# A change to a kernel

A Trainium2 kernel in raw Bass. Each change is traced through the code before it is run; then its result is given, and at the end why.

## The inputs

From the reference program:

~~~python
D_MODEL = 2048
BATCH = 1
SEQ = 256
DEPTH = 2
CHUNK = 64
N_A_LAYERS = DEPTH // 2
N_B_LAYERS = DEPTH - N_A_LAYERS
POOL_WINDOWS = (2, 4, 8, 16)
N_POOL_GROUPS = len(POOL_WINDOWS)
POOL_GROUP = D_MODEL // N_POOL_GROUPS
N_HEADS = 8
HEAD_DIM = D_MODEL // (2 * N_HEADS)
V_HEAD_DIM = 2 * HEAD_DIM
ROT_DIM = HEAD_DIM // 4
ROPE_THETA = 500000.0
D_FF = 4 * D_MODEL
Q_BLOCK = 128
EPS = 1e-6
kernel_name = "yoco_pool_diffattn_encoder"
_drawn_inputs = setup_inputs
def setup_inputs(seed: int = 0) -> dict:
    key = jax.random.key(seed)
    ks = jax.random.split(key, 16)
    f32 = jnp.float32
    nrm = lambda k, shape: jax.random.normal(k, shape, f32)
    x = nrm(ks[0], (BATCH, SEQ, D_MODEL))
    mix_norm = 1.0 + 0.02 * nrm(ks[1], (DEPTH, D_MODEL))
    mlp_norm = 1.0 + 0.02 * nrm(ks[2], (DEPTH, D_MODEL))
    pool_w = nrm(ks[3], (N_A_LAYERS, N_POOL_GROUPS, POOL_GROUP, POOL_GROUP)) * POOL_GROUP ** -0.5
    pool_scale = 1.0 + 0.02 * nrm(ks[4], (N_A_LAYERS, D_MODEL))
    kv_norm = 1.0 + 0.02 * nrm(ks[5], (D_MODEL,))
    w_kv = nrm(ks[6], (D_MODEL, 2 * D_MODEL)) * D_MODEL ** -0.5
    w_q = nrm(ks[7], (N_B_LAYERS, D_MODEL, D_MODEL)) * D_MODEL ** -0.5
    lam = 0.1 * nrm(ks[8], (N_B_LAYERS, 4, HEAD_DIM))
    subln = 1.0 + 0.02 * nrm(ks[9], (N_B_LAYERS, V_HEAD_DIM))
    w_o = nrm(ks[10], (N_B_LAYERS, D_MODEL, D_MODEL)) * D_MODEL ** -0.5
    w_mlp_in = nrm(ks[11], (DEPTH, D_MODEL, D_FF)) * D_MODEL ** -0.5
    w_mlp_out = nrm(ks[12], (DEPTH, D_FF, D_MODEL)) * D_FF ** -0.5
    final_norm = 1.0 + 0.02 * nrm(ks[13], (D_MODEL,))
    return {"x": x, "mix_norm": mix_norm, "mlp_norm": mlp_norm, "pool_w": pool_w,
            "pool_scale": pool_scale, "kv_norm": kv_norm, "w_kv": w_kv, "w_q": w_q,
            "lam": lam, "subln": subln, "w_o": w_o, "w_mlp_in": w_mlp_in,
            "w_mlp_out": w_mlp_out, "final_norm": final_norm}
def setup_inputs(seed=0):
    import zlib
    import numpy as np
    out = dict(_drawn_inputs(seed))
    spreads = {}
    factors = {'mix_norm': 3.575,
     'mlp_norm': 2.721,
     'pool_scale': 3.861,
     'kv_norm': 6.576,
     'subln': 7.792,
     'final_norm': 2.789}
    for name, (base, spread) in spreads.items():
        noise = np.random.default_rng([zlib.crc32(name.encode()), seed]).standard_normal(out[name].shape)
        drawn = base * np.exp(spread * noise) if base else spread * noise
        out[name] = __import__('jax').numpy.asarray(drawn.astype(out[name].dtype))
    for name, factor in factors.items():
        out[name] = (out[name] * factor).astype(out[name].dtype)
    return out
~~~

## The kernel

This version passes the check below. Parts that the changes do not touch are left out, as marked.

~~~python
import math
from contextlib import ExitStack
import numpy as np
import concourse.bass as bass
from concourse import mybir
F32 = mybir.dt.float32
F32R = mybir.dt.float32r
ACT = mybir.ActivationFunctionType
ALU = mybir.AluOpType
AX = mybir.AxisListType
P = 128
D = 2048
SEQ = 256
TB = SEQ // P
FF = 4 * D
SW = 512
NG = D // SW
HALVES = 2 * NG
RAW = 4
HEADS = 8
HD = 128
VD = 256
PAIRS = HEADS // 2
ROT = HD // 4
CHUNK = 64
WINDOWS = (2, 4, 8, 16)
REACH = P + max(WINDOWS)
EPS = 1e-6
SM_SCALE = HD ** -0.5
LAM_INIT = 0.8 - 0.6 * math.exp(-0.3 * 1)
MASKED = -3.0e38
NJ = FF // SW
S_POOL = 0
S_MLP = (1, 1 + 2 * NJ + 3 * PAIRS + PAIRS)
S_KV = 1 + 2 * NJ
S_Q = S_KV + 2 * PAIRS
S_O = S_Q + PAIRS
STRIPS = S_MLP[1] + 2 * NJ
H_POOL = 0
H_MLP = (NG, NG + NG * NJ + NG * PAIRS)
H_O = NG + NG * NJ
R_H = {0: 0, 1: NG + NJ}
R_U = {0: NG}
R_K = R_H[1] + NG
ATT = []
# ... lines 46 to 50 left out
R_ATT = {what: R_K + PAIRS + n for n, what in enumerate(ATT)}
R_H[2] = R_K + PAIRS + len(ATT)
R_U[1] = R_H[2] + NG
X_H = {0: 0, 1: NG + NJ}
X_U = {0: NG}
X_O = X_H[1] + NG
X_H[2] = X_O + PAIRS
X_U[1] = X_H[2] + NG
C_IDENT, C_MASK, C_COS, C_SIN = 0, P, P + 384, P + 384 + TB * 4 * ROT
C_END = C_SIN + TB * 4 * ROT
C_BAND, C_COUNT = 0, 4 * 384
C_POOL_END = C_COUNT + 4 * SEQ
DVE_PIECES = [(0, slice(0, D // 2)), (0, slice(D // 2, D)), (1, slice(D // 2, D))]
ACT_PIECES = [(1, slice(0, D // 2))]
G_MIX, G_MLP, G_KV, G_SUB, G_ROWS = 0, 32, 64, 80, 82
def shape_constants():
    keep = np.zeros((P, C_END), np.float32)
    keep[:, C_IDENT:C_IDENT + P] = np.eye(P, dtype=np.float32)
# ... lines 69 to 78 left out
    for at, tab in ((C_COS, cc), (C_SIN, ss)):
        full = np.broadcast_to(tab, (TB, P, 4, ROT)).transpose(1, 0, 2, 3)
        keep[:, at:at + TB * 4 * ROT] = full.reshape(P, -1).astype(np.float32)
    pool = np.zeros((P, C_POOL_END), np.float32)
    t = np.arange(SEQ)[:, None]
    s = np.arange(SEQ)[None, :]
    for g, w in enumerate(WINDOWS):
        count = np.minimum(np.arange(SEQ) + 1, w)
        band = ((t <= s) & (t > s - w)).astype(np.float32) - np.diag(count).astype(np.float32)
        pool[:, C_BAND + g * 384:C_BAND + g * 384 + 256] = band[:P]
        pool[:, C_BAND + g * 384 + 256:C_BAND + (g + 1) * 384] = band[P:, P:]
        pool[:, C_COUNT + g * SEQ:C_COUNT + (g + 1) * SEQ] = (np.float32(1) / count.astype(np.float32))[None]
    return keep, pool
def trunk(nc, x, mix_norm, mlp_norm, pool_w, pool_scale, kv_norm, w_kv, w_q, lam, subln, w_o,
          w_mlp_in, w_mlp_out, final_norm, keep_consts, pool_consts, out):
    with ExitStack() as ctx:
        def sb(name, shape, dt=F32, scope=ctx):
            return scope.enter_context(nc.sbuf_tensor(name, shape, dt))
        def sem(name):
            return ctx.enter_context(nc.semaphore(name))
        h = sb("h", [P, TB, D])
        keep = sb("keep", [P, C_END])
        gain = sb("gain", [P, G_ROWS])
        sub_gain = sb("sub_gain", [P, 2])
        ssq = sb("ssq", [P, 5, TB, NG])
        ssum = sb("ssum", [P, 5, TB])
        mean = sb("mean", [P, 5, TB])
        rms = sb("rms", [P, 5, TB])
# ... lines 107 to 118 left out
        raw = sb("raw", [P, RAW, 2, SW])
        w_hi = sb("w_hi", [P, HALVES, 2, SW], F32R)
        w_lo = sb("w_lo", [P, HALVES, 2, SW], F32R)
# ... lines 122 to 133 left out
        scratch = sb("scratch", [P, 10752])
        def place(at, *shape):
            n = int(np.prod(shape))
            ap = scratch[:, at:at + n]
            if len(shape) == 2:
                ap = ap.rearrange("p (a b) -> p a b", b=shape[1])
            if len(shape) == 3:
                ap = ap.rearrange("p (a b c) -> p a b c", b=shape[1], c=shape[2])
            return ap
        x_norm = place(0, TB, D)
        pool_keep = place(4096, C_POOL_END)
        scale_row = place(4096 + C_POOL_END, D)
        scaled = place(4096 + C_POOL_END + D + 512, TB, SW)
        gain_rows = place(4096 + C_POOL_END + D + 512, P)
        relu = place(0, TB, SW)
        hidden = place(1024, TB, SW)
        junk = place(2048, TB, SW)
# ... lines 151 to 156 left out
        rope_b = place(9472, TB, 4, ROT)
        o_n = place(9728, TB, SW)
        psum = [ctx.enter_context(nc.psum_tensor(f"bank{i}", [P, 512], F32)) for i in range(8)]
        X = psum[0:2]
        PAIR = (psum[2:4], psum[4:6])
        T = psum[6:8]
        x_landed = [sem(f"x_landed{tb}") for tb in range(TB)]
        x_squared = sem("x_squared")
        keep_landed = sem("keep_landed")
        pool_landed = sem("pool_landed")
        scale_landed = sem("scale_landed")
        gains_landed = sem("gains_landed")
        lam_landed = sem("lam_landed")
        final_landed = sem("final_landed")
        raw_landed = [sem(f"raw_landed{i}") for i in range(RAW)]
        hi_ready = sem("hi_ready")
        lo_ready = sem("lo_ready")
# ... lines 174 to 178 left out
        ssq_done = sem("ssq_done")
        sum_done = sem("sum_done")
        mean_done = sem("mean_done")
        rms_done = sem("rms_done")
        half_set = sem("half_set")
        gains_turned = sem("gains_turned")
        gains_ready = sem("gains_ready")
        x_normed = sem("x_normed")
        band_done = sem("band_done")
        pooled_done = sem("pooled_done")
        pooled_hi = sem("pooled_hi")
        pooled_lo = sem("pooled_lo")
        scaled_done = sem("scaled_done")
        relu_done = sem("relu_done")
        hidden_done = sem("hidden_done")
        kq_out = sem("kq_out")
# ... lines 195 to 217 left out
        result_act = sem("result_act")
        stored = sem("stored")
        def a_tile(kt):
            return (a_hi0[:, kt, :], a_lo0[:, kt, :]) if kt < 8 else (a_hi1[:, kt - 8, :], a_lo1[:, kt - 8, :])
        def b_tile(kt):
            return b_hi[:, kt, :], b_lo[:, kt, :]
        def by_block(ap):
            return ap.rearrange("p (b t) -> p b t", b=TB)
        def pooled(kt):
            return x_norm[:, :, kt * P:(kt + 1) * P]
        def o_tile(t, c):
            return a_tile(4 * t + c) if t < 2 else b_tile(4 * (t - 2) + c)
        U_FIRST, U_LAST = 8, 12
        block = ctx.enter_context(nc.Block())
        @block.sync
        def _(sp):
            def load_strip(s, source, first=False):
                for n in range(HALVES):
                    if not (first and n < RAW):
                        sp.wait_ge(lo_ready, s * HALVES + n - RAW + 1)
                    sp.dma_start(raw[:, n % RAW], source(n // 2, n % 2)).then_inc(raw_landed[n % RAW], 16)
            in_view = w_mlp_in.rearrange("l (c p) n -> l p c n", p=P)
            out_view = w_mlp_out.rearrange("l (c p) n -> l p c n", p=P)
# ... lines 241 to 244 left out
            def in_rows(view, col):
                return lambda g, hf: view[:, 4 * g + 2 * hf:4 * g + 2 * hf + 2, bass.ds(col, SW)]
            def out_rows(view, j):
                return lambda g, hf: view[:, bass.ds(4 * j + 2 * hf, 2), SW * g:SW * (g + 1)]
            def load_mlp(layer):
                s0 = S_MLP[layer]
                load_strip(s0, in_rows(in_view[layer], 0))
                load_strip(s0 + 1, in_rows(in_view[layer], SW))
                with nc.sync.Fori(1, NJ - 1) as j:
                    load_strip(s0 + 2 * j, out_rows(out_view[layer], j - 1))
                    load_strip(s0 + 2 * j + 1, in_rows(in_view[layer], (j + 1) * SW))
                load_strip(s0 + 2 * NJ - 2, out_rows(out_view[layer], NJ - 2))
                load_strip(s0 + 2 * NJ - 1, out_rows(out_view[layer], NJ - 1))
            for tb in range(TB):
                sp.dma_start(h[:, tb, :], x[0, tb * P:(tb + 1) * P, :]).then_inc(x_landed[tb], 16)
            sp.dma_start(keep[:], keep_consts).then_inc(keep_landed, 16)
            sp.dma_start(pool_keep, pool_consts).then_inc(pool_landed, 16)
            load_strip(S_POOL, lambda g, hf: pool_view[0, g][:, 2 * hf:2 * hf + 2, :], first=True)
            load_mlp(0)
            with nc.sync.Fori(0, PAIRS) as j:
                load_strip(S_KV + 2 * j, in_rows(kv_view, j * SW))
                load_strip(S_KV + 2 * j + 1, in_rows(kv_view, j * SW + D))
            with nc.sync.Fori(0, PAIRS) as t:
                load_strip(S_Q + t, in_rows(q_view[0], t * SW))
            with nc.sync.Fori(0, PAIRS) as t:
                load_strip(S_O + t, out_rows(o_view[0], t))
            sp.wait_ge(o_done, 2 * PAIRS)
            sp.dma_start(final_row, final_norm.partition_broadcast(P)).then_inc(final_landed, 16)
            load_mlp(1)
            for i, (tb, cols) in enumerate(DVE_PIECES):
                sp.wait_ge(result_dve, i + 1)
                sp.dma_start(out[0, tb * P:(tb + 1) * P, cols], result[:, tb, cols]).then_inc(stored, 16)
            sp.wait_ge(stored, 16 * (len(DVE_PIECES) + len(ACT_PIECES)))
        @block.gpsimd
        def _(pool):
            nc.gpsimd.memset(neg_half[:], -0.5).then_inc(half_set, 1)
            pool.wait_ge(half_set, 1)
            def inv_rms(k):
                pool.wait_ge(mean_done, k + 1)
                nc.gpsimd.tensor_tensor(rms[:, k, :], mean[:, k, :], neg_half[:, 0:TB], ALU.pow).then_inc(rms_done, 1)
            for k in range(3):
                inv_rms(k)
            for t in range(PAIRS):
                pool.wait_ge(o_mean_done, t + 1)
                nc.gpsimd.tensor_tensor(o_rms[:, t, :], o_mean[:, t, :], neg_half[:], ALU.pow).then_inc(o_rms_done, 1)
            for k in range(3, 5):
                inv_rms(k)
        @block.scalar
        def _(act):
            def split(s, g, first=False):
                for n in (2 * g, 2 * g + 1):
                    act.wait_ge(raw_landed[n % RAW], 16 * (2 * s + n // RAW + 1))
                    if not first:
                        act.wait_ge(pe_done, (s - 1) * HALVES + n + 1)
                    nc.scalar.activation(w_hi[:, n], raw[:, n % RAW], ACT.Copy).then_inc(hi_ready, 1)
            def h_squares(k, n, count):
                act.wait_ge(h_added, count)
                for tb in range(TB):
                    done = 1 + (k - 1) * TB * NG + n * TB + tb
                    if n > 0:
                        act.wait_ge(ssq_done, done - 1)
                    nc.scalar.activation(junk[:, tb] if k > 1 else x_norm[:, tb, n * SW:(n + 1) * SW],
                                         h[:, tb, n * SW:(n + 1) * SW], ACT.Square,
                                         accum_out=ssq[:, k, tb, n:n + 1]).then_inc(ssq_done, 1)
            def h_hi(k, n):
                if k == 0 and n == 0:
                    act.wait_ge(gains_ready, 1)
                for b in range(2):
                    act.wait_ge(t_ready, 2 * (R_H[k] + n) + b + 1)
                    for c in (2 * b, 2 * b + 1):
                        src = T[b][:, (c % 2) * SEQ:(c % 2 + 1) * SEQ]
                        kt = 4 * n + c
                        if k == 1:
                            nc.scalar.activation(b_tile(kt)[0], src, ACT.Copy, scale=gain[:, G_MIX + 16 + kt:G_MIX + 17 + kt])
                            col = G_KV + kt
                        else:
                            col = G_MLP + (16 if k == 2 else 0) + kt
                        last = nc.scalar.activation(a_tile(kt)[0], src, ACT.Copy, scale=gain[:, col:col + 1])
                    last.then_inc(t_hi, 1)
            def u_hi(j, layer, at):
                for b in range(2):
                    act.wait_ge(t_ready, 2 * (j + R_U[layer]) + b + 1)
                    nc.scalar.activation(b_hi[:, at + 2 * b:at + 2 * b + 2, :], T[b][:].rearrange("p (c t) -> p c t", c=2),
                                         ACT.Copy).then_inc(t_hi, 1)
            def u_relu(j, layer, s, banks):
                act.wait_ge(pe_done, s * HALVES + HALVES)
                for tb in range(TB):
                    nc.scalar.activation(relu[:, tb], banks[tb][:], ACT.Relu,
                                         scale=rms[:, 2 * layer + 1, tb:tb + 1]).then_inc(relu_done, 1)
            def mlp(layer):
                s0, k = S_MLP[layer], 2 * layer
                for g in range(NG):
                    if g == 3:
                        act.wait_ge(rms_done, k + 2)
                        u_relu(0, layer, s0, PAIR[0])
                    split(s0 + 1, g)
                    if g < 2:
                        h_hi(k, g + 2)
                for g in range(NG):
                    if g == 3:
                        act.wait_ge(hidden_done, TB * (NJ * layer + 1))
                        u_relu(1, layer, s0 + 1, X)
                    split(s0 + 2, g)
                    if g == 1:
                        u_hi(0, layer, U_FIRST)
                with nc.scalar.Fori(1, NJ - 1) as j:
                    for g in range(NG):
                        split(s0 + 2 * j + 1, g)
                    for g in range(NG):
                        if g == 3:
                            act.wait_ge(hidden_done, (j + NJ * layer + 1) * TB)
                            u_relu(j + 1, layer, s0 + 2 * j + 1, X)
                        split(s0 + 2 * j + 2, g)
                        if g == 1:
                            u_hi(j, layer, U_FIRST)
                for g in range(NG):
                    split(s0 + 2 * NJ - 1, g)
                    if g == 1:
                        u_hi(NJ - 1, layer, U_LAST)
                for g in range(NG):
                    if layer == 0:
                        split(s0 + 2 * NJ, g)
                    h_squares(k + 2, g, H_MLP[layer] + NG * (NJ - 1) + g + 1)
                    if layer == 0 and g >= 2:
                        h_hi(1, g - 2)
            act.dma_start(gain_rows[G_MIX:G_MIX + 32, :], mix_norm.rearrange("l (k p) -> (l k) p", p=P)).then_inc(gains_landed, 16)
            act.dma_start(gain_rows[G_MLP:G_MLP + 32, :], mlp_norm.rearrange("l (k p) -> (l k) p", p=P)).then_inc(gains_landed, 16)
            act.dma_start(gain_rows[G_KV:G_KV + 16, :], kv_norm.rearrange("(k p) -> k p", p=P)).then_inc(gains_landed, 16)
            act.dma_start(gain_rows[G_SUB:G_SUB + 2, :], subln.rearrange("l (k p) -> (l k) p", p=P)).then_inc(gains_landed, 16)
            act.wait_ge(x_landed[0], 16)
            nc.scalar.activation(x_norm[:, 0, :], h[:, 0, :], ACT.Square, accum_out=ssq[:, 0, 0, 0:1]).then_inc(ssq_done, 1)
            act.dma_start(scale_row, pool_scale.rearrange("l d -> (l d)").partition_broadcast(P)).then_inc(scale_landed, 16)
            act.wait_ge(rms_done, 1)
            for n in range(NG):
                for tb in range(TB):
                    cols = slice(n * SW, (n + 1) * SW)
                    nc.scalar.activation(x_norm[:, tb, cols], h[:, tb, cols], ACT.Copy,
                                         scale=rms[:, 0, tb:tb + 1]).then_inc(x_normed, 1)
                if n == 1:
                    split(0, 0, first=True)
            def pooled_to_hi(n):
                for c in range(4):
                    act.wait_ge(pooled_done, 4 * n + c + 1)
                    nc.scalar.activation(by_block(b_tile(4 * n + c)[0]), pooled(4 * n + c), ACT.Copy).then_inc(pooled_hi, 1)
            pooled_to_hi(0)
            split(0, 1, first=True)
            pooled_to_hi(1)
            split(0, 2, first=True)
            split(0, 3, first=True)
            for g in range(NG):
                if g + 2 < NG:
                    pooled_to_hi(g + 2)
                split(1, g)
                h_squares(1, g, H_POOL + g + 1)
                if g >= 2:
                    h_hi(0, g - 2)
            mlp(0)
            def kq_copy(i, s, r):
                act.wait_ge(pe_done, s * HALVES + HALVES)
                act.wait_ge(t_ready, r)
                for tb in range(TB):
                    nc.scalar.activation(kq[:, tb], PAIR[i][tb][:], ACT.Copy, scale=rms[:, 2, tb:tb + 1]).then_inc(kq_out, 1)
            for g in range(NG):
                if g == 3:
                    act.wait_ge(rms_done, 3)
                    kq_copy(0, S_KV, 2 * R_K)
                split(S_KV + 1, g)
# ... lines 412 to 430 left out
            for t in range(2 * PAIRS):
                s = S_Q + t
                for g in range(NG):
# ... lines 434 to 451 left out
                    if g == 1 and 0 <= t - 3 < PAIRS:
                        for b in range(2):
                            act.wait_ge(t_ready, 2 * R_ATT[("o", t - 3)] + b + 1)
                            for c in (2 * b, 2 * b + 1):
                                last = nc.scalar.activation(o_tile(t - 3, c)[0], T[b][:, (c % 2) * SEQ:(c % 2 + 1) * SEQ],
                                                            ACT.Copy, scale=sub_gain[:, c % 2:c % 2 + 1])
                            last.then_inc(t_hi, 1)
                    if g == 1 and 0 <= t - 1 < PAIRS:
                        exps(t - 1, (0, 1))
# ... lines 461 to 464 left out
            mlp(1)
            act.wait_ge(rms_done, 5)
            act.wait_ge(gained, NG)
            for i, (tb, cols) in enumerate(ACT_PIECES):
                nc.scalar.activation(result[:, tb, cols], result[:, tb, cols], ACT.Copy, scale=rms[:, 4, tb:tb + 1]).then_inc(result_act, 1)
                act.wait_ge(result_act, i + 1)
                act.dma_start(out[0, tb * P:(tb + 1) * P, cols], result[:, tb, cols]).then_inc(stored, 16)
        @block.vector
        def _(dve):
            def split(s, g):
                for n in (2 * g, 2 * g + 1):
                    dve.wait_ge(hi_ready, s * HALVES + n + 1)
                    nc.vector.tensor_tensor(w_lo[:, n], raw[:, n % RAW], w_hi[:, n].bitcast(F32), ALU.subtract).then_inc(lo_ready, 1)
            def norm_mean(k):
                dve.wait_ge(ssq_done, 1 + k * TB * NG)
                if k:
                    nc.vector.tensor_reduce(ssum[:, k, :], ssq[:, k], AX.X, ALU.add).then_inc(sum_done, 1)
                    dve.wait_ge(sum_done, k)
                src = ssum[:, k, :] if k else ssq[:, 0, :, 0]
                nc.vector.tensor_scalar(mean[:, k, :], src, 1.0 / D, EPS, ALU.mult, ALU.add).then_inc(mean_done, 1)
            def h_lo(k, n):
                for b in range(2):
                    dve.wait_ge(t_hi, 2 * (X_H[k] + n) + b + 1)
                    for c in (2 * b, 2 * b + 1):
                        src = T[b][:, (c % 2) * SEQ:(c % 2 + 1) * SEQ]
                        kt = 4 * n + c
                        if k == 1:
                            hi, lo = b_tile(kt)
                            nc.vector.scalar_tensor_tensor(lo, src, gain[:, G_MIX + 16 + kt:G_MIX + 17 + kt], hi.bitcast(F32),
                                                           ALU.mult, ALU.subtract)
                            col = G_KV + kt
                        else:
                            col = G_MLP + (16 if k == 2 else 0) + kt
                        hi, lo = a_tile(kt)
                        last = nc.vector.scalar_tensor_tensor(lo, src, gain[:, col:col + 1], hi.bitcast(F32), ALU.mult, ALU.subtract)
                    last.then_inc(t_taken, 1)
            def u_lo(j, layer, at):
                for b in range(2):
                    dve.wait_ge(t_hi, 2 * (j + X_U[layer]) + b + 1)
                    tiles = slice(at + 2 * b, at + 2 * b + 2)
                    nc.vector.tensor_tensor(b_lo[:, tiles, :], T[b][:].rearrange("p (c t) -> p c t", c=2),
                                            b_hi[:, tiles, :].bitcast(F32), ALU.subtract).then_inc(t_taken, 1)
            def u_square(j, layer, banks):
                for tb in range(TB):
                    dve.wait_ge(relu_done, (j + NJ * layer) * TB + tb + 1)
                    nc.vector.scalar_tensor_tensor(hidden[:, tb], banks[tb][:], rms[:, 2 * layer + 1, tb:tb + 1], relu[:, tb],
                                                   ALU.mult, ALU.mult).then_inc(hidden_done, 1)
            def h_add(s, g):
                dve.wait_ge(pe_done, s * HALVES + 2 * g + 2)
                cols = slice(g * SW, (g + 1) * SW)
                for tb in range(TB):
                    last = nc.vector.tensor_tensor(h[:, tb, cols], PAIR[g % 2][tb][:], h[:, tb, cols], ALU.add)
                last.then_inc(h_added, 1)
            def mlp(layer):
                s0, k = S_MLP[layer], 2 * layer
                for g in range(NG):
                    if g == 3:
                        dve.wait_ge(rms_done, k + 2)
                        u_square(0, layer, PAIR[0])
                    split(s0 + 1, g)
                    if g < 2:
                        h_lo(k, g + 2)
                for g in range(NG):
                    if g == 3:
                        u_square(1, layer, X)
                    split(s0 + 2, g)
                    if g == 1:
                        u_lo(0, layer, U_FIRST)
                with nc.vector.Fori(1, NJ - 1) as j:
                    for g in range(NG):
                        h_add(s0 + 2 * j, g)
                        split(s0 + 2 * j + 1, g)
                    for g in range(NG):
                        if g == 3:
                            u_square(j + 1, layer, X)
                        split(s0 + 2 * j + 2, g)
                        if g == 1:
                            u_lo(j, layer, U_FIRST)
                for g in range(NG):
                    h_add(s0 + 2 * NJ - 2, g)
                    split(s0 + 2 * NJ - 1, g)
                    if g == 1:
                        u_lo(NJ - 1, layer, U_LAST)
                for g in range(NG):
                    h_add(s0 + 2 * NJ - 1, g)
                    if layer == 1:
                        cols = slice(g * SW, (g + 1) * SW)
                        dve.wait_ge(final_landed, 16)
                        dve.wait_ge(h_added, H_MLP[1] + NG * (NJ - 1) + g + 1)
                        for tb in range(TB):
                            last = nc.vector.tensor_tensor(result[:, tb, cols], h[:, tb, cols], final_row[:, cols], ALU.mult)
                        last.then_inc(gained, 1)
                    if s0 + 2 * NJ < STRIPS:
                        split(s0 + 2 * NJ, g)
                        if g >= 2:
                            h_lo(1, g - 2)
            dve.wait_ge(x_landed[1], 16)
            nc.vector.tensor_tensor_reduce(x_norm[:, 1, :], h[:, 1, :], h[:, 1, :], 1.0, 0.0, ALU.mult, ALU.add,
                                           ssq[:, 0, 1, 0:1]).then_inc(x_squared, 1)
            dve.wait_ge(x_squared, 1)
            norm_mean(0)
            dve.wait_ge(gains_turned, 1)
            nc.vector.tensor_copy(gain[:], X[0][:, 0:G_ROWS]).then_inc(gains_ready, 1)
            dve.wait_ge(gains_ready, 1)
            nc.vector.tensor_scalar(sub_gain[:], gain[:, G_SUB:G_SUB + 2], 1.0 - LAM_INIT, None, ALU.mult).then_inc(gains_ready, 1)
            dve.wait_ge(pool_landed, 16)
            def pooled_parts(n):
                for c in range(4):
                    kt = 4 * n + c
                    dve.wait_ge(band_done, 2 * n + c // 2 + 1)
                    nc.vector.scalar_tensor_tensor(pooled(kt), by_block(T[c // 2][:, (c % 2) * SEQ:(c % 2 + 1) * SEQ]),
                                                   gain[:, G_MIX + kt:G_MIX + kt + 1],
                                                   by_block(pool_keep[:, C_COUNT + n * SEQ:C_COUNT + (n + 1) * SEQ]),
                                                   ALU.mult, ALU.mult).then_inc(pooled_done, 1)
                for c in range(4):
                    kt = 4 * n + c
                    dve.wait_ge(pooled_hi, kt + 1)
                    hi, lo = b_tile(kt)
                    nc.vector.tensor_tensor(by_block(lo), pooled(kt), by_block(hi.bitcast(F32)), ALU.subtract).then_inc(pooled_lo, 1)
            split(0, 0)
            pooled_parts(0)
            split(0, 1)
            pooled_parts(1)
            split(0, 2)
            split(0, 3)
            dve.wait_ge(scale_landed, 16)
            for g in range(NG):
                if g + 2 < NG:
                    pooled_parts(g + 2)
                dve.wait_ge(pe_done, 2 * g + 2)
                if g:
                    dve.wait_ge(h_added, g)
                cols = slice(g * SW, (g + 1) * SW)
                for tb in range(TB):
                    nc.vector.tensor_tensor(scaled[:, tb], PAIR[g % 2][tb][:], scale_row[:, cols], ALU.mult).then_inc(scaled_done, 1)
                for tb in range(TB):
                    dve.wait_ge(scaled_done, TB * g + tb + 1)
                    last = nc.vector.tensor_tensor(h[:, tb, cols], scaled[:, tb], h[:, tb, cols], ALU.add)
                last.then_inc(h_added, 1)
                split(1, g)
                if g >= 2:
                    h_lo(0, g - 2)
            norm_mean(1)
            mlp(0)
            norm_mean(2)
            def rope(i):
                dve.wait_ge(kq_out, (i + 1) * TB)
                heads = kq.rearrange("p b (c d) -> p b c d", d=HD)
                cos = keep[:, C_COS:C_COS + TB * 4 * ROT].rearrange("p (b c d) -> p b c d", b=TB, d=ROT)
                sin = keep[:, C_SIN:C_SIN + TB * 4 * ROT].rearrange("p (b c d) -> p b c d", b=TB, d=ROT)
                hr = ROT // 2
                nc.vector.tensor_tensor(rope_a, heads[:, :, :, 0:ROT], cos, ALU.mult).then_inc(rope_parts, 1)
                nc.vector.tensor_tensor(rope_b[:, :, :, 0:hr], heads[:, :, :, hr:ROT], sin[:, :, :, 0:hr], ALU.mult).then_inc(rope_parts, 1)
                nc.vector.tensor_tensor(rope_b[:, :, :, hr:ROT], heads[:, :, :, 0:hr], sin[:, :, :, hr:ROT], ALU.mult).then_inc(rope_parts, 1)
                dve.wait_ge(rope_parts, (i + 1) * 3)
                nc.vector.tensor_tensor(heads[:, :, :, 0:ROT], rope_a, rope_b, ALU.add).then_inc(rope_done, 1)
            def v_out(j):
                dve.wait_ge(pe_done, (j * 2 + S_KV + 2) * HALVES)
                for tb in range(TB):
                    last = nc.vector.tensor_scalar(v[:, tb, bass.ds(j * SW, SW)], PAIR[1][tb][:], rms[:, 2, tb:tb + 1], None, ALU.mult)
                last.then_inc(v_done, 1)
            def k_turned(j):
                for b in range(2):
                    dve.wait_ge(t_ready, 2 * (j + R_K) + b + 1)
                    nc.vector.tensor_copy(k_t[:, bass.ds(j * 4 + 2 * b, 2), :], T[b][:].rearrange("p (c t) -> p c t", c=2)).then_inc(t_taken, 1)
            for g in range(NG):
                if g == 3:
                    dve.wait_ge(rms_done, 3)
                    rope(0)
                split(S_KV + 1, g)
# ... lines 635 to 653 left out
            QB = (slice(0, 128), slice(128, 384))
# ... lines 655 to 736 left out
            for tb, cols in DVE_PIECES:
                nc.vector.tensor_scalar(result[:, tb, cols], result[:, tb, cols], rms[:, 4, tb:tb + 1], None, ALU.mult).then_inc(result_dve, 1)
        @block.tensor
        def _(pe):
            ident = keep[:, C_IDENT:C_IDENT + P]
            def group(s, g, tiles, banks, start, stop):
                for hf in range(2):
                    n = 2 * g + hf
                    pe.wait_ge(lo_ready, s * HALVES + n + 1)
                    for kk in range(2):
                        hi, lo = tiles[2 * hf + kk]
                        begin = start and hf == 0 and kk == 0
                        end = stop and hf == 1 and kk == 1
                        for tb in range(TB):
# ... lines 751 to 753 left out
                            last = nc.tensor.matmul(banks[tb][:], lo[:, tok], w_hi[:, n, kk, :], start=False, stop=end)
                    last.then_inc(pe_done, 1)
            def in_group(s, g, tile, banks):
                group(s, g, [tile(4 * g + c) for c in range(4)], banks, g == 0, g == 3)
            def turn(r, source, first=False):
                for b in range(2):
                    if first:
                        pe.wait_ge(pooled_done, 4 * NG - 2 + 2 * b)
                    else:
                        pe.wait_ge(t_taken, (r - 1) * 2 + b + 1)
                    for c in (2 * b, 2 * b + 1):
                        for tb in range(TB):
                            at = (c % 2) * SEQ + tb * P
                            last = nc.tensor.transpose(T[b][:, at:at + P], source(tb, c), ident)
                    last.then_inc(t_ready, 1)
            def turn_h(k, n, count):
                pe.wait_ge(h_added, count)
                turn(R_H[k] + n, lambda tb, c: h[:, tb, n * SW + c * P:n * SW + (c + 1) * P], first=(k == 0 and n == 0))
            def turn_u(j, layer):
                pe.wait_ge(hidden_done, (j + NJ * layer + 1) * TB)
                turn(j + R_U[layer], lambda tb, c: hidden[:, tb, c * P:(c + 1) * P])
            def out_strip(s, at, layer, j, hooks):
                pe.wait_ge(t_taken, (j + R_U[layer]) * 2 + 2)
                for g in range(NG):
                    pe.wait_ge(h_added, j * NG + (H_MLP[layer] + g - 1))
                    group(s, g, [b_tile(at + c) for c in range(4)], PAIR[g % 2], True, True)
                    hooks(g)
            def mlp(layer):
                s0, k, h0 = S_MLP[layer], 2 * layer, H_MLP[layer]
                pe.wait_ge(h_added, h0 - 1)
                for g in range(NG):
                    pe.wait_ge(t_taken, 2 * (R_H[k] + g) + 2)
                    in_group(s0, g, a_tile, PAIR[0])
                    if g < 2:
                        turn_h(k, g + 2, h0 - NG + g + 3)
                if layer == 0:
                    pe.wait_ge(gains_ready, 1)
                else:
                    pe.wait_ge(o_done, 2 * PAIRS)
                for g in range(NG):
                    in_group(s0 + 1, g, a_tile, X)
                    if g == 1:
                        turn_u(0, layer)
                with nc.tensor.Fori(1, NJ - 1) as j:
                    out_strip(s0 + 2 * j, U_FIRST, layer, j - 1, lambda g: None)
                    pe.wait_ge(hidden_done, (j + NJ * layer + 1) * TB)
                    for g in range(NG):
                        in_group(s0 + 2 * j + 1, g, a_tile, X)
                        if g == 1:
                            turn_u(j, layer)
                out_strip(s0 + 2 * NJ - 2, U_FIRST, layer, NJ - 2, lambda g: turn_u(NJ - 1, layer) if g == 1 else None)
                done = h0 + NG * (NJ - 1)
                out_strip(s0 + 2 * NJ - 1, U_LAST, layer, NJ - 1,
                          lambda g: turn_h(1, g - 2, done + g - 1) if g >= 2 and layer == 0 else None)
            pe.wait_ge(keep_landed, 16)
            pe.wait_ge(gains_landed, 64)
            nc.tensor.transpose(X[0][:, 0:G_ROWS], gain_rows[0:G_ROWS, :], ident[0:G_ROWS, 0:G_ROWS]).then_inc(gains_turned, 1)
            def bands(n):
                pe.wait_ge(x_normed, TB * (n + 1))
                for b in range(2):
                    if n:
                        pe.wait_ge(pooled_done, 4 * n - 2 + 2 * b)
                    for c in (2 * b, 2 * b + 1):
                        cols = slice((4 * n + c) * P, (4 * n + c + 1) * P)
                        at = (c % 2) * SEQ
                        band = C_BAND + n * 384
                        nc.tensor.matmul(T[b][:, at:at + REACH], x_norm[:, 0, cols], pool_keep[:, band:band + REACH],
                                         start=True, stop=False, skip_group_check=True)
                        last = nc.tensor.matmul(T[b][:, at + P:at + SEQ], x_norm[:, 1, cols], pool_keep[:, band + 256:band + 384],
                                                start=False, stop=True, skip_group_check=True)
                    last.then_inc(band_done, 1)
            pe.wait_ge(pool_landed, 16)
            bands(0)
            bands(1)
            for g in range(NG):
                pe.wait_ge(pooled_lo, 4 * (g + 1))
                if g >= 2:
                    pe.wait_ge(h_added, g - 1)
# ... lines 832 to 837 left out
            kq4 = lambda tb, c: kq[:, tb, c * HD:(c + 1) * HD]
            def kv_pair(j, first):
                if first:
                    pe.wait_ge(h_added, H_O - 1)
# ... lines 842 to 861 left out
            def scores(t, hc):
                k = k_t[:, 4 * t + hc, :]
                nc.tensor.matmul(X[hc % 2][:, 0:128], q_t[:, hc, 0:P], k[:, 0:P], start=True, stop=True)
                nc.tensor.matmul(X[hc % 2][:, 128:384], q_t[:, hc, P:SEQ], k, start=True, stop=True).then_inc(scores_done, 1)
# ... lines 866 to 926 left out
_INS = ["x", "mix_norm", "mlp_norm", "pool_w", "pool_scale", "kv_norm", "w_kv", "w_q", "lam", "subln",
        "w_o", "w_mlp_in", "w_mlp_out", "final_norm"]
def kernel(**inputs):
    import concourse.bacc as bacc
    from concourse.bass_utils import run_bass_kernel_spmd
    nc = bacc.Bacc("TRN2", target_bir_lowering=False, num_devices=1)
    arrays = {f"in_{n}": np.ascontiguousarray(inputs[n]) for n in _INS}
    arrays["keep_consts"], arrays["pool_consts"] = shape_constants()
    args = [nc.dram_tensor(n, a.shape, mybir.dt.from_np(a.dtype), kind="ExternalInput").ap() for n, a in arrays.items()]
    out = nc.dram_tensor("out", (1, SEQ, D), F32, kind="ExternalOutput").ap()
    trunk(nc, *args, out)
    return run_bass_kernel_spmd(nc, [arrays], core_ids=[0]).results[0]["out"]
~~~

## The check

Each version is built for the chip and then run in the instruction-level simulator with its race detector on. The run must end, and the outputs must be finite and agree with the reference within bounds. A version can fail by a data race, a semaphore race, a deadlock, NaN or inf, wrong values, a read of memory that it has not written, or a refusal by the build. The simulator fills memory that was never written with NaN and refuses most reads of bytes that still belong to an earlier tile. The race detector takes semaphore waits and drains, with what follows from them, as order. Queue order serves between TensorE's matmuls and transposes, except in the row-tile case below; on another engine it does not order a compute instruction's write after an earlier compute instruction's read, whatever the distance. It also counts as data races, when nothing orders them, two engines on one PSUM bank and 32-partition quadrant, reads included; two matmuls from different row tiles of one tiling mode into one bank and quadrant; and two Pool instructions in which different Q7 cores both read or both write the same 16 partitions, the cores being counted from each operand's start partition. A wait on an engine's compute instruction covers its earlier compute instructions. Most reads of SBUF or PSUM bytes last written under another tensor's name are refused, padding included.

## Change 1, to the kernel above

~~~diff
--- before.py
+++ after.py
@@ -58,8 +58,7 @@
 X_U[1] = X_H[2] + NG
 C_IDENT, C_MASK, C_COS, C_SIN = 0, P, P + 384, P + 384 + TB * 4 * ROT
 C_END = C_SIN + TB * 4 * ROT
-C_BAND, C_COUNT = 0, 4 * 384
-C_POOL_END = C_COUNT + 4 * SEQ
+C_POOL_END = 4 * 384
 DVE_PIECES = [(0, slice(0, D // 2)), (0, slice(D // 2, D)), (1, slice(D // 2, D))]
 ACT_PIECES = [(1, slice(0, D // 2))]
 G_MIX, G_MLP, G_KV, G_SUB, G_ROWS = 0, 32, 64, 80, 82
@@ -85,9 +84,9 @@
     for g, w in enumerate(WINDOWS):
         count = np.minimum(np.arange(SEQ) + 1, w)
         band = ((t <= s) & (t > s - w)).astype(np.float32) - np.diag(count).astype(np.float32)
-        pool[:, C_BAND + g * 384:C_BAND + g * 384 + 256] = band[:P]
-        pool[:, C_BAND + g * 384 + 256:C_BAND + (g + 1) * 384] = band[P:, P:]
-        pool[:, C_COUNT + g * SEQ:C_COUNT + (g + 1) * SEQ] = (np.float32(1) / count.astype(np.float32))[None]
+        band = (band / count[None]).astype(np.float32)
+        pool[:, g * 384:g * 384 + 256] = band[:P]
+        pool[:, g * 384 + 256:(g + 1) * 384] = band[P:, P:]
     return keep, pool
 def trunk(nc, x, mix_norm, mlp_norm, pool_w, pool_scale, kv_norm, w_kv, w_q, lam, subln, w_o,
           w_mlp_in, w_mlp_out, final_norm, keep_consts, pool_consts, out):
@@ -140,7 +139,7 @@
             if len(shape) == 3:
                 ap = ap.rearrange("p (a b c) -> p a b c", b=shape[1], c=shape[2])
             return ap
-        x_norm = place(0, TB, D)
+        squares = place(0, TB, D)
         pool_keep = place(4096, C_POOL_END)
         scale_row = place(4096 + C_POOL_END, D)
         scaled = place(4096 + C_POOL_END + D + 512, TB, SW)
@@ -160,8 +159,9 @@
         X = psum[0:2]
         PAIR = (psum[2:4], psum[4:6])
         T = psum[6:8]
-        x_landed = [sem(f"x_landed{tb}") for tb in range(TB)]
+        x_landed = [sem(f"x_landed{i}") for i in range(2 * TB)]
         x_squared = sem("x_squared")
+        ident_landed = sem("ident_landed")
         keep_landed = sem("keep_landed")
         pool_landed = sem("pool_landed")
         scale_landed = sem("scale_landed")
@@ -183,9 +183,8 @@
         half_set = sem("half_set")
         gains_turned = sem("gains_turned")
         gains_ready = sem("gains_ready")
-        x_normed = sem("x_normed")
+        band_scaled = sem("band_scaled")
         band_done = sem("band_done")
-        pooled_done = sem("pooled_done")
         pooled_hi = sem("pooled_hi")
         pooled_lo = sem("pooled_lo")
         scaled_done = sem("scaled_done")
@@ -221,10 +220,6 @@
             return (a_hi0[:, kt, :], a_lo0[:, kt, :]) if kt < 8 else (a_hi1[:, kt - 8, :], a_lo1[:, kt - 8, :])
         def b_tile(kt):
             return b_hi[:, kt, :], b_lo[:, kt, :]
-        def by_block(ap):
-            return ap.rearrange("p (b t) -> p b t", b=TB)
-        def pooled(kt):
-            return x_norm[:, :, kt * P:(kt + 1) * P]
         def o_tile(t, c):
             return a_tile(4 * t + c) if t < 2 else b_tile(4 * (t - 2) + c)
         U_FIRST, U_LAST = 8, 12
@@ -255,11 +250,12 @@
                     load_strip(s0 + 2 * j + 1, in_rows(in_view[layer], (j + 1) * SW))
                 load_strip(s0 + 2 * NJ - 2, out_rows(out_view[layer], NJ - 2))
                 load_strip(s0 + 2 * NJ - 1, out_rows(out_view[layer], NJ - 1))
-            for tb in range(TB):
-                sp.dma_start(h[:, tb, :], x[0, tb * P:(tb + 1) * P, :]).then_inc(x_landed[tb], 16)
-            sp.dma_start(keep[:], keep_consts).then_inc(keep_landed, 16)
+            for i in range(2 * TB):
+                tb, cols = i // 2, slice(i % 2 * (D // 2), (i % 2 + 1) * (D // 2))
+                sp.dma_start(h[:, tb, cols], x[0, tb * P:(tb + 1) * P, cols]).then_inc(x_landed[i], 16)
             sp.dma_start(pool_keep, pool_consts).then_inc(pool_landed, 16)
             load_strip(S_POOL, lambda g, hf: pool_view[0, g][:, 2 * hf:2 * hf + 2, :], first=True)
+            sp.dma_start(keep[:, P:C_END], keep_consts[:, P:C_END]).then_inc(keep_landed, 16)
             load_mlp(0)
             with nc.sync.Fori(0, PAIRS) as j:
                 load_strip(S_KV + 2 * j, in_rows(kv_view, j * SW))
@@ -300,10 +296,10 @@
             def h_squares(k, n, count):
                 act.wait_ge(h_added, count)
                 for tb in range(TB):
-                    done = 1 + (k - 1) * TB * NG + n * TB + tb
+                    done = 3 + (k - 1) * TB * NG + n * TB + tb
                     if n > 0:
                         act.wait_ge(ssq_done, done - 1)
-                    nc.scalar.activation(junk[:, tb] if k > 1 else x_norm[:, tb, n * SW:(n + 1) * SW],
+                    nc.scalar.activation(junk[:, tb] if k > 1 else squares[:, tb, n * SW:(n + 1) * SW],
                                          h[:, tb, n * SW:(n + 1) * SW], ACT.Square,
                                          accum_out=ssq[:, k, tb, n:n + 1]).then_inc(ssq_done, 1)
             def h_hi(k, n):
@@ -367,33 +363,41 @@
                     h_squares(k + 2, g, H_MLP[layer] + NG * (NJ - 1) + g + 1)
                     if layer == 0 and g >= 2:
                         h_hi(1, g - 2)
+            act.dma_start(keep[:, 0:P], keep_consts[:, 0:P]).then_inc(ident_landed, 16)
             act.dma_start(gain_rows[G_MIX:G_MIX + 32, :], mix_norm.rearrange("l (k p) -> (l k) p", p=P)).then_inc(gains_landed, 16)
             act.dma_start(gain_rows[G_MLP:G_MLP + 32, :], mlp_norm.rearrange("l (k p) -> (l k) p", p=P)).then_inc(gains_landed, 16)
             act.dma_start(gain_rows[G_KV:G_KV + 16, :], kv_norm.rearrange("(k p) -> k p", p=P)).then_inc(gains_landed, 16)
             act.dma_start(gain_rows[G_SUB:G_SUB + 2, :], subln.rearrange("l (k p) -> (l k) p", p=P)).then_inc(gains_landed, 16)
-            act.wait_ge(x_landed[0], 16)
-            nc.scalar.activation(x_norm[:, 0, :], h[:, 0, :], ACT.Square, accum_out=ssq[:, 0, 0, 0:1]).then_inc(ssq_done, 1)
             act.dma_start(scale_row, pool_scale.rearrange("l d -> (l d)").partition_broadcast(P)).then_inc(scale_landed, 16)
-            act.wait_ge(rms_done, 1)
-            for n in range(NG):
-                for tb in range(TB):
-                    cols = slice(n * SW, (n + 1) * SW)
-                    nc.scalar.activation(x_norm[:, tb, cols], h[:, tb, cols], ACT.Copy,
-                                         scale=rms[:, 0, tb:tb + 1]).then_inc(x_normed, 1)
-                if n == 1:
-                    split(0, 0, first=True)
-            def pooled_to_hi(n):
-                for c in range(4):
-                    act.wait_ge(pooled_done, 4 * n + c + 1)
-                    nc.scalar.activation(by_block(b_tile(4 * n + c)[0]), pooled(4 * n + c), ACT.Copy).then_inc(pooled_hi, 1)
-            pooled_to_hi(0)
-            split(0, 1, first=True)
-            pooled_to_hi(1)
-            split(0, 2, first=True)
-            split(0, 3, first=True)
+            for i in range(3):
+                tb, cols = i // 2, slice(i % 2 * (D // 2), (i % 2 + 1) * (D // 2))
+                act.wait_ge(x_landed[i], 16)
+                nc.scalar.activation(squares[:, tb, cols], h[:, tb, cols], ACT.Square,
+                                     accum_out=ssq[:, 0, tb, i % 2:i % 2 + 1]).then_inc(ssq_done, 1)
+            def pool_split(n):
+                act.wait_ge(raw_landed[n % RAW], 16 * (n // RAW + 1))
+                nc.scalar.activation(w_hi[:, n], raw[:, n % RAW], ACT.Copy).then_inc(hi_ready, 1)
+            def pooled_to_hi(n, b):
+                act.wait_ge(band_done, 2 * n + b + 1)
+                for c in (2 * b, 2 * b + 1):
+                    kt = 4 * n + c
+                    nc.scalar.activation(b_tile(kt)[0], T[b][:, (c % 2) * SEQ:(c % 2 + 1) * SEQ], ACT.Copy,
+                                         scale=gain[:, G_MIX + kt:G_MIX + kt + 1]).then_inc(pooled_hi, 1)
+            pool_split(0)
+            act.wait_ge(gains_ready, 1)
+            pooled_to_hi(0, 0)
+            pool_split(1)
+            pooled_to_hi(0, 1)
+            pool_split(2)
+            pooled_to_hi(1, 0)
+            pool_split(3)
+            pooled_to_hi(1, 1)
+            for n in range(4, HALVES):
+                pool_split(n)
             for g in range(NG):
                 if g + 2 < NG:
-                    pooled_to_hi(g + 2)
+                    pooled_to_hi(g + 2, 0)
+                    pooled_to_hi(g + 2, 1)
                 split(1, g)
                 h_squares(1, g, H_POOL + g + 1)
                 if g >= 2:
@@ -476,12 +480,10 @@
                     dve.wait_ge(hi_ready, s * HALVES + n + 1)
                     nc.vector.tensor_tensor(w_lo[:, n], raw[:, n % RAW], w_hi[:, n].bitcast(F32), ALU.subtract).then_inc(lo_ready, 1)
             def norm_mean(k):
-                dve.wait_ge(ssq_done, 1 + k * TB * NG)
-                if k:
-                    nc.vector.tensor_reduce(ssum[:, k, :], ssq[:, k], AX.X, ALU.add).then_inc(sum_done, 1)
-                    dve.wait_ge(sum_done, k)
-                src = ssum[:, k, :] if k else ssq[:, 0, :, 0]
-                nc.vector.tensor_scalar(mean[:, k, :], src, 1.0 / D, EPS, ALU.mult, ALU.add).then_inc(mean_done, 1)
+                dve.wait_ge(ssq_done, 3 + k * TB * NG)
+                nc.vector.tensor_reduce(ssum[:, k, :], ssq[:, k] if k else ssq[:, 0, :, 0:2], AX.X, ALU.add).then_inc(sum_done, 1)
+                dve.wait_ge(sum_done, k + 1)
+                nc.vector.tensor_scalar(mean[:, k, :], ssum[:, k, :], 1.0 / D, EPS, ALU.mult, ALU.add).then_inc(mean_done, 1)
             def h_lo(k, n):
                 for b in range(2):
                     dve.wait_ge(t_hi, 2 * (X_H[k] + n) + b + 1)
@@ -558,9 +560,9 @@
                         split(s0 + 2 * NJ, g)
                         if g >= 2:
                             h_lo(1, g - 2)
-            dve.wait_ge(x_landed[1], 16)
-            nc.vector.tensor_tensor_reduce(x_norm[:, 1, :], h[:, 1, :], h[:, 1, :], 1.0, 0.0, ALU.mult, ALU.add,
-                                           ssq[:, 0, 1, 0:1]).then_inc(x_squared, 1)
+            dve.wait_ge(x_landed[3], 16)
+            nc.vector.tensor_tensor_reduce(squares[:, 1, D // 2:D], h[:, 1, D // 2:D], h[:, 1, D // 2:D], 1.0, 0.0, ALU.mult, ALU.add,
+                                           ssq[:, 0, 1, 1:2]).then_inc(x_squared, 1)
             dve.wait_ge(x_squared, 1)
             norm_mean(0)
             dve.wait_ge(gains_turned, 1)
@@ -568,29 +570,35 @@
             dve.wait_ge(gains_ready, 1)
             nc.vector.tensor_scalar(sub_gain[:], gain[:, G_SUB:G_SUB + 2], 1.0 - LAM_INIT, None, ALU.mult).then_inc(gains_ready, 1)
             dve.wait_ge(pool_landed, 16)
-            def pooled_parts(n):
-                for c in range(4):
-                    kt = 4 * n + c
-                    dve.wait_ge(band_done, 2 * n + c // 2 + 1)
-                    nc.vector.scalar_tensor_tensor(pooled(kt), by_block(T[c // 2][:, (c % 2) * SEQ:(c % 2 + 1) * SEQ]),
-                                                   gain[:, G_MIX + kt:G_MIX + kt + 1],
-                                                   by_block(pool_keep[:, C_COUNT + n * SEQ:C_COUNT + (n + 1) * SEQ]),
-                                                   ALU.mult, ALU.mult).then_inc(pooled_done, 1)
-                for c in range(4):
+            dve.wait_ge(rms_done, 1)
+            bands = pool_keep.rearrange("p (g s) -> p g s", s=384)
+            nc.vector.tensor_scalar(bands[:, :, 0:SEQ], bands[:, :, 0:SEQ], rms[:, 0, 0:1], None, ALU.mult).then_inc(band_scaled, 1)
+            nc.vector.tensor_scalar(bands[:, :, SEQ:384], bands[:, :, SEQ:384], rms[:, 0, 1:2], None, ALU.mult).then_inc(band_scaled, 1)
+            def pool_split(n):
+                dve.wait_ge(hi_ready, n + 1)
+                nc.vector.tensor_tensor(w_lo[:, n], raw[:, n % RAW], w_hi[:, n].bitcast(F32), ALU.subtract).then_inc(lo_ready, 1)
+            def pooled_to_lo(n, b):
+                for c in (2 * b, 2 * b + 1):
                     kt = 4 * n + c
                     dve.wait_ge(pooled_hi, kt + 1)
                     hi, lo = b_tile(kt)
-                    nc.vector.tensor_tensor(by_block(lo), pooled(kt), by_block(hi.bitcast(F32)), ALU.subtract).then_inc(pooled_lo, 1)
-            split(0, 0)
-            pooled_parts(0)
-            split(0, 1)
-            pooled_parts(1)
-            split(0, 2)
-            split(0, 3)
+                    nc.vector.scalar_tensor_tensor(lo, T[b][:, (c % 2) * SEQ:(c % 2 + 1) * SEQ], gain[:, G_MIX + kt:G_MIX + kt + 1],
+                                                   hi.bitcast(F32), ALU.mult, ALU.subtract).then_inc(pooled_lo, 1)
+            pool_split(0)
+            pooled_to_lo(0, 0)
+            pool_split(1)
+            pooled_to_lo(0, 1)
+            pool_split(2)
+            pooled_to_lo(1, 0)
+            pool_split(3)
+            pooled_to_lo(1, 1)
+            for n in range(4, HALVES):
+                pool_split(n)
             dve.wait_ge(scale_landed, 16)
             for g in range(NG):
                 if g + 2 < NG:
-                    pooled_parts(g + 2)
+                    pooled_to_lo(g + 2, 0)
+                    pooled_to_lo(g + 2, 1)
                 dve.wait_ge(pe_done, 2 * g + 2)
                 if g:
                     dve.wait_ge(h_added, g)
@@ -608,6 +616,7 @@
             mlp(0)
             norm_mean(2)
             def rope(i):
+                dve.wait_ge(keep_landed, 16)
                 dve.wait_ge(kq_out, (i + 1) * TB)
                 heads = kq.rearrange("p b (c d) -> p b c d", d=HD)
                 cos = keep[:, C_COS:C_COS + TB * 4 * ROT].rearrange("p (b c d) -> p b c d", b=TB, d=ROT)
@@ -758,7 +767,7 @@
             def turn(r, source, first=False):
                 for b in range(2):
                     if first:
-                        pe.wait_ge(pooled_done, 4 * NG - 2 + 2 * b)
+                        pe.wait_ge(pooled_lo, 4 * NG - 2 + 2 * b)
                     else:
                         pe.wait_ge(t_taken, (r - 1) * 2 + b + 1)
                     for c in (2 * b, 2 * b + 1):
@@ -805,24 +814,23 @@
                 done = h0 + NG * (NJ - 1)
                 out_strip(s0 + 2 * NJ - 1, U_LAST, layer, NJ - 1,
                           lambda g: turn_h(1, g - 2, done + g - 1) if g >= 2 and layer == 0 else None)
-            pe.wait_ge(keep_landed, 16)
+            pe.wait_ge(ident_landed, 16)
             pe.wait_ge(gains_landed, 64)
             nc.tensor.transpose(X[0][:, 0:G_ROWS], gain_rows[0:G_ROWS, :], ident[0:G_ROWS, 0:G_ROWS]).then_inc(gains_turned, 1)
             def bands(n):
-                pe.wait_ge(x_normed, TB * (n + 1))
                 for b in range(2):
                     if n:
-                        pe.wait_ge(pooled_done, 4 * n - 2 + 2 * b)
+                        pe.wait_ge(pooled_lo, 4 * n - 2 + 2 * b)
                     for c in (2 * b, 2 * b + 1):
                         cols = slice((4 * n + c) * P, (4 * n + c + 1) * P)
                         at = (c % 2) * SEQ
-                        band = C_BAND + n * 384
-                        nc.tensor.matmul(T[b][:, at:at + REACH], x_norm[:, 0, cols], pool_keep[:, band:band + REACH],
+                        band = n * 384
+                        nc.tensor.matmul(T[b][:, at:at + REACH], h[:, 0, cols], pool_keep[:, band:band + REACH],
                                          start=True, stop=False, skip_group_check=True)
-                        last = nc.tensor.matmul(T[b][:, at + P:at + SEQ], x_norm[:, 1, cols], pool_keep[:, band + 256:band + 384],
+                        last = nc.tensor.matmul(T[b][:, at + P:at + SEQ], h[:, 1, cols], pool_keep[:, band + 256:band + 384],
                                                 start=False, stop=True, skip_group_check=True)
                     last.then_inc(band_done, 1)
-            pe.wait_ge(pool_landed, 16)
+            pe.wait_ge(band_scaled, 2)
             bands(0)
             bands(1)
             for g in range(NG):
~~~

### Trace

1. Hunks in order.
- Constants: `C_POOL_END` falls from 2560 to 1536; bands are divided by `count` on the host.
- `x_norm` becomes `squares`; `scale_row`, `scaled` and `gain_rows` move down 1024 floats.
- Semaphores: four `x_landed`, new `ident_landed` and `band_scaled`; `x_normed` and `pooled_done` go.
- SP: x loads in four halves; `keep[:, P:C_END]` loads after the pool strip.
- ACT: `done` base 3; identity DMA; three squares; `pool_split`; `pooled_to_hi` reads T.
- DVE: `norm_mean` base 3 with a reduce for k=0; bands scaled in place by `rms[:, 0]`; `pooled_to_lo` reads T; `rope` waits `keep_landed`.
- PE: `turn` and `bands` wait on `pooled_lo`; `bands` reads `h`; waits on `ident_landed` and `band_scaled`.

2. Layout. `squares` 0..4095, `pool_keep` 4096..5631, `scale_row` 5632..7679, `scaled` 8192..9215, `gain_rows` 8192..8319. The first four are disjoint. `gain_rows` shares bytes with `scaled`; the PE transpose that reads it increments `gains_turned`, which DVE awaits long before writing `scaled`. The placements on lines 151 to 156 are left out.

3. First norm. ACT squares i=0,1,2 each wait `x_landed[i]` and fill `ssq[:,0,0,0]`, `[0,0,1]`, `[0,1,0]`; DVE fills `[0,1,1]` after `x_landed[3]`. `norm_mean(0)` waits `ssq_done` ≥3 and follows `x_squared` ≥1, then reduces `ssq[:, 0, :, 0:2]`, all four written. Counts: k=1 adds 8, giving 11 = 3+8; k=4 gives 35. `sum_done` reaches k+1 after the reduce of norm k. `h_squares(1, 1)`, tb=0: `done` = 5, wait 4, already produced by n=0. Does `h_squares(1, 0)` overwrite `squares` unordered with the first squares? It waits `h_added` ≥1, a DVE increment that follows `x_squared` and `ssq_done` ≥3. Closed.

4. Values. Partition p of `bands[:, :, 0:SEQ]` is token p, scaled by `rms[:,0,0]`; columns 256..383 are tokens 128+p, scaled by `rms[:,0,1]`. The matmul gives Σ_t h[t,c]·rms[t]·band[t,s]/count[s], then the gain per channel partition: the same product as before. The scaling follows `pool_landed` and `rms_done` ≥1; PE waits `band_scaled` ≥2, which through `rms_done` also covers all four x landings. The two in-place ops touch disjoint columns.

5. T banks. `bands(0)` writes T[0] (`band_done` 1) and T[1] (2). ACT reads T[b] after `band_done` 2n+b+1. `bands(1)`, b=0 waits `pooled_lo` ≥2, b=1 ≥4; `bands(3)` would wait 10 and 12; the first `turn` waits 14 and 16, the last reads of T[0] (kt 12, 13) and T[1] (kt 14, 15). Each `pooled_lo` follows its `pooled_hi`, so PE writes are ordered after both readers.

Are ACT and DVE kept apart on one bank? ACT, `pooled_to_hi(0, 0)`: c=0 reads `T[0][:, 0:256]` and increments `pooled_hi` to 1; c=1 reads `T[0][:, 256:512]` and increments it to 2. DVE, `pooled_to_lo(0, 0)`: kt=0 does `dve.wait_ge(pooled_hi, kt + 1)`, value 1, then reads `T[0][:, 0:256]` on all 128 partitions. That wait covers ACT's c=0 only. The earlier DVE wait in `pool_split(0)` is `hi_ready` ≥1, from ACT's `pool_split(0)`, which precedes `pooled_to_hi(0, 0)`, so it adds nothing. ACT has no wait between c=0 and c=1. ACT's second read and DVE's first read of bank T[0] are therefore unordered in both directions. The Trainium skill, "PSUM — Partial Sum Buffer", states that two engines on one bank and quadrant collide, read against read included, even on disjoint columns; the check counts this as a data race. In `h_hi` the increment `last.then_inc(t_hi, 1)` comes once per bank, after both columns, and the old pooled code had DVE alone reading T. The new code increments per column. The same gap recurs for every even kt: kt=2 on T[1] waits 3 while ACT's kt=3 reads T[1]; kt=14 waits 15 while kt=15 reads T[1].

6. `h` as matmul operand. Does DVE's add into `h[:, tb, cols g]` race with `bands` reading `h`? `bands(n)` reads columns 512n..512n+511. The add for g waits `pe_done` ≥2g+2 and follows `pooled_to_lo(g+2, ·)` or earlier ones, which follow `band_done` for that n. For g=0, `bands(2)` reads columns 1024..1535, disjoint from 0..511. For g=3, `pooled_lo` of n=3 is already past. `h` is F32 in SBUF, as `x_norm` was.

7. Deadlock, start. ACT: identity and gains DMAs, squares, `pool_split(0)`, wait `gains_ready`. DVE: `norm_mean(0)`, `gains_turned` (PE needs only ACT's DMAs), copy, scaling, `band_scaled` 2. PE `bands(0)`; ACT hi(0,0), split 1, hi(0,1), split 2, hi(1,0) needs `band_done` 3, hence `pooled_lo` 2, which DVE gives after split 0. hi(1,1) needs `pooled_lo` 4, given after DVE's split 1. `pool_split(4)` waits `raw_landed[0]` ≥32; SP issues n=4 after `lo_ready` ≥1. n=7 waits `raw_landed[3]` ≥32 after `lo_ready` 4. All of these are met. The placement of `bands(2)` and `bands(3)` is on lines 832 to 837, left out; the order of waits around them matches the old one with `pooled_lo` 6, 8, 10, 12, and 6 and 8 are reached before the loop.

8. `keep`. The identity lands under `ident_landed`, which PE awaits before its first transpose. The rest is issued after strip 0's n=7; `rope(0)` waits `keep_landed` before cos and sin. The mask readers are left out; any on DVE after `rope(0)` follow that wait. `keep_landed` and `ident_landed` each have one DMA.

9. `gain` reads. ACT waits `gains_ready` ≥1 before `pooled_to_hi`; both increments come from DVE in order, the second after its own wait on the first. `scalar_tensor_tensor` has one PSUM tensor input, which is legal.

10. Weighing. Counts, values, layout and progress hold on the printed lines. The one fault is step 5: ACT's read of `T[0][:, 256:512]` and DVE's read of `T[0][:, 0:256]` have no semaphore between them on any schedule, and it is met at the first pooled tile. The forecast is a PSUM bank conflict reported as a data race.

Verdict before the run: it fails with a data race (chance of passing: 4 in 100).

### Result

The version failed with a data race.

~~~text
PsumBankConflict: PSUM bank conflict (core 0): DVE READ(bank6) and the earlier Activation READ(bank6) both use PSUM bank 6, partitions 0-31, and nothing orders them: the earlier instruction is Activation instruction #12 and engine DVE is only synchronized with Activation instructions through #11.
Prior Instruction I-843 : ACT Activation out=[dt.float32r@b_hi_set+256:[[4096, 128], [1, 256]]] in=[dt.float32@bank6_set+256:[[512, 128], [1, 256]], 0, dt.float32@gain_set+1:[[82, 128], [1, 1]], 0] func=ActivationFunctionType.Copy  update:S[pooled_hi]++1
Current Instruction I-2055 : DVE TensorScalarPtr wait:S[pooled_hi]>=1 out=[dt.float32r@b_lo_set:[[4096, 128], [1, 256]]] in=[dt.float32@bank6_set:[[512, 128], [1, 256]], dt.float32@gain_set:[[82, 128], [1, 1]], dt.float32@b_hi_set:[[4096, 128], [1, 256]]] op0=AluOpType.mult reverse0=False op1=AluOpType.subtract reverse1=False apply_transpose=False is_tensor_scalar_addr=False is_scalar_tensor_tensor=True is_tensor_tensor_scan=False negate_second_output=False  update:S[pooled_lo]++1
~~~

## Trying a fix

Step 5 found this fault: bank6 is `T[0]`, I-843 is ACT's c=1 read at +256 and I-2055 DVE's kt=0 read behind `pooled_hi`>=1. A repair must make DVE wait for both columns, count `4 * n + 2 * b + 2`; that one wait serves every n and b.

~~~diff
--- before.py
+++ after.py
@@ -581,5 +581,5 @@
                 for c in (2 * b, 2 * b + 1):
                     kt = 4 * n + c
-                    dve.wait_ge(pooled_hi, kt + 1)
+                    dve.wait_ge(pooled_hi, 4 * n + 2 * b + 2)
                     hi, lo = b_tile(kt)
                     nc.vector.scalar_tensor_tensor(lo, T[b][:, (c % 2) * SEQ:(c % 2 + 1) * SEQ], gain[:, G_MIX + kt:G_MIX + kt + 1],
~~~

The waits become 2, 4, up to 16, each reached by ACT's second column of that bank, so its reads finish before DVE's start. ACT's next read of the bank follows `band_done`, which follows `pooled_lo`. No cycle arises: ACT's `pooled_to_hi(n, b)` needs nothing from DVE between its two columns. The remaining risk is a second fault in the left-out mask readers, the scratch placements or the pool strip's PE lines; the printed orders and counts speak for a pass. Chance of passing: 88 in 100.

The patched version passed the check.

The pass confirms that the per-bank wait closes this fault and that no second one shows under the check; the patched version was not run on a chip. It is a cure that adds no order beyond need: the odd `kt` wait keeps its value, and only the even one rises by one. It gives up only the overlap of DVE's first column with ACT's second in one bank. The "must" in the try is too strong: making ACT's second read wait on `pooled_lo` for DVE's first read would also order the two.

## Why change 1 failed

The deciding rule comes from the Trainium skill, "PSUM — Partial Sum Buffer": two engines that access one bank and quadrant at the same time collide, read against read and on disjoint columns too. In the passing kernel DVE alone read T in this phase, and ACT read the SBUF copy `pooled(kt)`, so a wait per column was enough. On silicon, that page reports `PSUM_COLLISION` with status 1004 and mostly wrong data for colliding readers when the accesses overlap.

The trace in hindsight. The forecast before the first run was right, and step 5 decided it. Steps 2, 7 and 8 rested partly on left-out lines: the scratch placements, the position of `bands(2)` and `bands(3)`, and the readers of the mask in `keep`. The patched version passed, which settles those doubts for the check, along with the counts of step 3 and the values of step 4. The recurrences at kt=2 and kt=14 are the same fault, and the repair's waits of 4 and 16 cover them.

To carry over. When a change makes two engines access the same PSUM bank and quadrant, reads included, check that every access of one is ordered before or after every access of the other by semaphores. A wait that covers only the columns they share is not enough while the first engine still has an unordered access to that bank and quadrant.
